# A change to a kernel

A Trainium2 kernel in Tile. Each change is traced through the code before it is run; then its result is given, and at the end why.

## The inputs

From the reference program:

~~~python
D_MODEL = 1024
BATCH = 1
SEQ = 256
DEPTH = 2
N_A = DEPTH // 2
N_B = DEPTH - N_A
N_META = 16
POOL_WINDOWS = (2, 4, 8, 16)
N_POOL_GROUPS = len(POOL_WINDOWS)
POOL_GROUP_DIM = D_MODEL // N_POOL_GROUPS
MAX_WINDOW = max(POOL_WINDOWS)
N_HEADS = 8
QK_NOPE_DIM = 128
QK_ROPE_DIM = 64
V_HEAD_DIM = 128
Q_LORA_RANK = 384
KV_LORA_RANK = 256
ROPE_THETA = 10000.0
ATTN_SCALE = (QK_NOPE_DIM + QK_ROPE_DIM) ** -0.5
Q_BLOCK = 128
N_EXPERT_GROUPS = 4
EXPERTS_PER_GROUP = 8
N_EXPERTS = N_EXPERT_GROUPS * EXPERTS_PER_GROUP
TOP_K_IN_GROUP = 2
D_EXPERT = 256
MOE_GROUP_ROWS = 256
RMS_EPS = 1e-6
NEG_INF = -1e30
D_FF = 2816
NORM_EPS = 1e-6
NSA_HEADS = 8
NSA_KV_HEADS = 2
NSA_GROUP = NSA_HEADS // NSA_KV_HEADS
NSA_HEAD_DIM = 64
CMP_BLOCK = 32
CMP_STRIDE = 16
SEL_BLOCK = 64
SEL_TOPK = 16
WINDOW = 512
FORCE_SCORE = 1e4
SSD_HEADS = 16
SSD_HEAD_DIM = 64
SSD_D_INNER = SSD_HEADS * SSD_HEAD_DIM
SSD_GROUPS = 2
SSD_STATE = 128
SSD_CONV = 4
SSD_CHUNK = 128
SSD_NORM_EPS = 1e-5
def setup_inputs(seed=0):
    out = dict(first_inputs(seed))
    for name, value in second_inputs(seed + 1).items():
        if name != "x":
            out[name + "_2"] = value
    return out
def setup_inputs(seed=0):
    import zlib
    import numpy as np
    out = dict(_drawn_inputs(seed))
    spreads = {}
    factors = {'b_q_norm': 3.362,
     'router_g_bias': 3.202,
     'a_cmp_pe_k_2': 191.128,
     'a_cmp_pe_v_2': 8.0,
     'c_w1_2': 8.0,
     'c_w2_2': 8.0,
     'c_ln_b_2': 5.739,
     'c_k_k_2': 7.438}
    for name, (base, spread) in spreads.items():
        noise = np.random.default_rng([zlib.crc32(name.encode()), seed]).standard_normal(out[name].shape)
        drawn = base * np.exp(spread * noise) if base else spread * noise
        out[name] = __import__('jax').numpy.asarray(drawn.astype(out[name].dtype))
    for name, factor in factors.items():
        out[name] = (out[name] * factor).astype(out[name].dtype)
    return out
~~~

## The kernel

This version passes the check below. Parts that the changes do not touch are left out, as marked.

~~~python
import math
from contextlib import ExitStack, contextmanager
from itertools import zip_longest
import numpy as np
import concourse.bass as bass
import concourse.tile as tile
from concourse import mybir
F32 = mybir.dt.float32
R32 = mybir.dt.float32r
BF16 = mybir.dt.bfloat16
I32 = mybir.dt.int32
AF = mybir.ActivationFunctionType
OP = mybir.AluOpType
AX = mybir.AxisListType
PSUM = bass.MemoryType.PSUM
P = 128
D = 1024
S = 256
# ... lines 19 to 61 left out
def tables():
    i = np.arange(P)
    inv = 10000.0 ** (-np.arange(0, 64, 2, dtype=np.float32) / np.float32(64))
# ... lines 65 to 82 left out
    same = (i[:, None] // 64) == (i[None, :] // 64)
# ... lines 84 to 189 left out
def setup(tc, st, I):
    c = Ctx()
    c.tc, c.nc, c.I = tc, tc.nc, I
    nc = c.nc
    c.cst = st.enter_context(tc.tile_pool(name="cst", bufs=1))
# ... lines 195 to 197 left out
    c.ones = c.cst.tile([P, P], F32, name="ones")
# ... lines 199 to 204 left out
    c.halves, c.half = [], 0
# ... lines 206 to 208 left out
def ring(c, n):
    with c.tc.tile_pool(name=f"ring{len(c.places)}", bufs=1) as p:
# ... lines 211 to 225 left out
def bank(c):
    c.n += 1
    c.turn += 1
    i = c.rot[c.turn % len(c.rot)]
    return c.ps.tile([P, 512], F32, tag=f"ps{i}", name=f"p{c.n}")
@contextmanager
def kept(c, n):
    rot, out = c.rot, []
    for i in rot[-n:]:
        def f(i=i):
            c.n += 1
            return c.ps.tile([P, 512], F32, tag=f"ps{i}", name=f"p{c.n}")
        out.append(f)
    c.rot = rot[:-n]
    yield out
    c.rot = rot
def weave(source, most):
    live, now, n = [], 0.0, 0
    while True:
# ... lines 245 to 253 left out
        now = max(now, e[0])
# ... lines 255 to 266 left out
def halves(c, n):
    with c.tc.tile_pool(name=f"hl{c.n}", bufs=1, side="right") as p:
# ... lines 269 to 279 left out
    c.last = [c.nc.scalar.activation(h[:, :n], w[:, o:o + n], AF.Copy),
              c.nc.vector.tensor_tensor(l[:, :n], w[:, o:o + n], h[:, :n], op=OP.subtract)]
# ... lines 282 to 289 left out
        self.c, self.name, self.K, self.nb, self.free = c, name, K, K * M, free
# ... lines 291 to 330 left out
    def first(self, outs, src, two=2):
# ... lines 332 to 395 left out
class Squares:
    def __init__(self, c, pool, K, name="sum"):
        self.c, self.pool, self.K, self.name, self.k = c, pool, K, name, 0
    def add(self, x, stay=False):
# ... lines 400 to 413 left out
    def done(self, pool, fill=None):
# ... lines 415 to 425 left out
def warm(c, n, after):
    b = bank(c)
    one = c.ones.bitcast(BF16)
    with c.tc.issue_after(after.ins):
        for _ in range(n):
# ... lines 431 to 433 left out
def parts(c, h, l, x, scale=None):
# ... lines 435 to 439 left out
        nc.scalar.activation(h, x, AF.Copy, scale=scale)
        nc.vector.scalar_tensor_tensor(l, x, scale, h, op0=OP.mult, op1=OP.subtract)
def pool_mixer(c, x, v):
    nc, tc = c.nc, c.tc
    tk = toks(L)
    with ExitStack() as st:
# ... lines 446 to 477 left out
        for m in range(KD):
            q = bank(c)
            for t, o, n in tk:
                r = min(144, L - o)
                b = t * 576 + m // 2 * r
                nc.tensor.matmul(q[:, o:o + r], z[:n, t, m * P:m * P + P], band[:n, b:b + r], start=t == 0, stop=t == 2,
                                 skip_group_check=True)
# ... lines 485 to 510 left out
class Route:
# ... lines 512 to 517 left out
    def chunk(self, k):
# ... lines 519 to 524 left out
        for t, o, n in self.tok:
            xk = x[:, k, o:o + n]
            nc.tensor.matmul(self.lg[:n, t], xk, c.wr[:, k], start=k == 0 and t == 0, stop=k == KD - 1,
                             skip_group_check=True)
# ... lines 529 to 535 left out
def moe(c, x, N, layer, gain, then=None, route=None):
# ... lines 537 to 539 left out
    with ExitStack() as st:
# ... lines 541 to 553 left out
        with ExitStack() as s2:
# ... lines 555 to 581 left out
            eight = lambda t: t.rearrange("p t (g e) -> p t g e", g=4)
# ... lines 583 to 593 left out
            def pair():
                em = q.tile([P, T, NE], F32, name="em")
                e = eight(lg[:, :, 4:])
                for i in range(2):
                    m = mx[:, i]
                    nc.vector.tensor_reduce(m, e, axis=AX.X, op=OP.max)
                    yield
                    nc.vector.tensor_tensor(eight(E[:, i]), e, m[:, :, :, None].to_broadcast([P, T, 4, 8]),
                                            op=OP.is_equal)
                    yield
                    w = E[:, i].rearrange("p t (g e) -> p (t g) e", g=4)
                    yield from first_of(c, q, w, w, 8, f"e{i}")
                    if i == 0:
                        nc.vector.scalar_tensor_tensor(eight(em), eight(E[:, 0]), -3.3e38, e, op0=OP.mult, op1=OP.add)
                        e = eight(em)
                        yield
# ... lines 610 to 615 left out
            pr = bank(c)
# ... lines 617 to 654 left out
        def experts(lp, weights=None):
            G = 256
            for gg in range(NG // 2):
# ... lines 658 to 669 left out
                for k in range(KD):
                    xT.append(lp.tile([P, G], F32, name="xT", bufs=XT))
                    pg = bank(c)
# ... lines 673 to 681 left out
                for g in (2 * gg, 2 * gg + 1):
                    so = g % 2 * P
                    po = bank(c)
# ... lines 685 to 698 left out
                    pt = bank(c)
# ... lines 700 to 705 left out
                    for nh in range(2):
                        py = bank(c)
# ... lines 708 to 722 left out
                    for k in range(KD):
                        pz = bank(c)
                        nc.tensor.matmul(pz[:, :N], y[k // 4][:, k % 4 * P:k % 4 * P + P], sc, start=True, stop=True)
                        nc.vector.tensor_tensor(x[:, k], x[:, k], pz[:, :N], op=OP.add)
        with tc.tile_pool(name="exp", bufs=1) as lp:
# ... lines 728 to 736 left out
        more = nc.values_load(nr[:1, :1], min_val=0, max_val=8)
        with tc.For_i(0, more, 1):
            with tc.tile_pool(name="exs", bufs=1) as lp:
# ... lines 740 to 744 left out
            with tc.tile_pool(name="exq", bufs=1) as lp:
# ... lines 746 to 753 left out
def rope(c, p, out, raw, N, o, rows=P, name="rp"):
    nc = c.nc
    pr = bank(c)
# ... lines 757 to 769 left out
def mla(c, x, v, d, dq):
    nc, tc = c.nc, c.tc
    H = 8
    scale = 192.0 ** -0.5
    with ExitStack() as st:
# ... lines 775 to 786 left out
        with tc.tile_pool(name="proj", bufs=1) as q:
            def two(x, gain, n):
# ... lines 789 to 840 left out
        with tc.tile_pool(name="att", bufs=1) as q:
# ... lines 842 to 872 left out
            def head(hd):
# ... lines 874 to 889 left out
                for b in range(2):
                    n = NM + P + b * P
                    qs = slice(b * P, b * P + P)
                    pt = bank(c)
# ... lines 894 to 901 left out
                po = bank(c)
# ... lines 903 to 985 left out
        self.g = p.tile([P, KD], F32, name="pg")
# ... lines 987 to 1000 left out
        t = p.tile([P, S], F32, name="pt", bufs=4)
# ... lines 1002 to 1037 left out
def ffn(c, x, prev, d, wdn, gpre, gpost, then=None):
    nc, tc = c.nc, c.tc
    with ExitStack() as st:
# ... lines 1041 to 1049 left out
        for m in range(NF):
            pg = bank(c)
# ... lines 1052 to 1056 left out
            elif m == 1:
                pg = pn
# ... lines 1059 to 1074 left out
def run(*gens):
    todo = list(gens)
# ... lines 1077 to 1079 left out
def nsa_ssd(c, x, prev, v, d, then=None):
    nc, tc = c.nc, c.tc
    with ExitStack() as st:
# ... lines 1083 to 1100 left out
        with ExitStack() as s1:
# ... lines 1102 to 1110 left out
            R = []
            kcv = {}
            def tokens(t, n, out):
                pt = bank(c)
# ... lines 1115 to 1147 left out
            def cols(a, b):
                late = None
                n = 0
                for m in range(a, b):
                    if m == 0:
                        two, one = bank(c), bank(c)
# ... lines 1154 to 1169 left out
            def compress(i):
# ... lines 1171 to 1175 left out
                nc.scalar.activation(kp[64:, 0, :S - 1], kc[:64, 1:], AF.Copy)
                nc.scalar.activation(kp[:64, 1], kc[64:], AF.Copy)
                nc.vector.tensor_copy(kp[64:, 1, :S - 1], kc[64:, 1:])
                bt = q.tile([P, 16, 2, 15], F32, name="bt")
                for h in range(2):
                    for u in range(2):
                        a = kp[:, h, 16 * u:16 * u + 240].rearrange("p (c w t) -> p w c t", w=8, t=2)[:, :, :, 0]
                        e = pe[:, i, 8 * u:8 * u + 8, None].to_broadcast([P, 8, 15])
# ... lines 1184 to 1196 left out
                po = bank(c)
                if i == 0:
                    for h in range(2):
                        nc.tensor.matmul(po[64 * h:64 * h + 64, :15], w2[:64, 0], hs[:64, 15 * h:15 * h + 15],
                                         start=True, stop=True)
                    nc.vector.tensor_copy(kcm[:, :15], po[:, :15])
                else:
                    for g in range(4):
                        for h in range(2):
                            nc.tensor.matmul(po[32 * g:32 * g + 15, 64 * h:64 * h + 64], hs[:64, 15 * h:15 * h + 15],
                                             w2[:64, 1], start=True, stop=True)
                    for g in range(4):
                        nc.vector.tensor_copy(vcm[32 * g:32 * g + 15], po[32 * g:32 * g + 15, :P])
                yield 1, 0
            def rest():
                yield from cols(21, 27)
                yield from compress(0)
                yield from compress(1)
                yield from cols(27, 31)
            run(cols(0, 21))
            with tc.tile_pool(name="ssd", bufs=1) as q2:
                run(*ssd(c, q2, xc, zs, gdt, v, mh[:, 4:], ml[:, 4:]), rest())
        with ExitStack() as s1:
            h = Normed(c, x, v["n03"], 1.0)
            s1.enter_context(halves(c, 1))
            q = s1.enter_context(tc.tile_pool(name="nsa", bufs=1))
            part = q.tile([P, KD, S], F32, name="part")
            def outer():
                d = Dense(c, "w_outs", 8, KD)
                for m in range(KD):
# ... lines 1227 to 1231 left out
                    nc.scalar.activation(part[:, m], ps, AF.Copy)
# ... lines 1233 to 1238 left out
def nsa(c, q, qf, kf, vt, gdt, kcm, vcm, oh, ol):
    nc = c.nc
    gt = q.tile([P, 2, 24], F32, name="gt")
    nc.scalar.activation(gt, gdt[:, :, :24], AF.Tanh, scale=0.5)
# ... lines 1243 to 1247 left out
    def compressed(b):
        pk = [bank(c), bank(c)]
        for h in range(8):
            rw = slice(64 * (h // 4), 64 * (h // 4) + 64)
# ... lines 1252 to 1257 left out
        for g in range(2):
            pv = pk[g][:, :64].rearrange("p (h n) -> p h n", h=4)[:, :, :15]
            nc.vector.scalar_tensor_tensor(sv[:, 4 * g:4 * g + 4], pv, 0.125,
                                           ca[:, b:b + 1, :15].to_broadcast([P, 4, 15]), op0=OP.mult, op1=OP.add)
        m = q.tile([P, 8], F32, name="cmx", bufs=2)
        nc.vector.tensor_reduce(m, sv, axis=AX.X, op=OP.max)
        nc.vector.tensor_tensor(sv, sv, m[:, :, None].to_broadcast([P, 8, 15]), op=OP.subtract)
        nc.scalar.activation(sv, sv, AF.Exp)
        nc.vector.tensor_tensor(sv, sv, cm[:, b:b + 1, :15].to_broadcast([P, 8, 15]), op=OP.mult)
        nc.vector.tensor_reduce(m, sv, axis=AX.X, op=OP.add)
# ... lines 1268 to 1270 left out
        nc.vector.tensor_tensor(sv, sv, m[:, :, None].to_broadcast([P, 8, 15]), op=OP.mult)
        yield 1.7, 4
        pt = bank(c)
        for g in range(2):
            nc.tensor.transpose(pt[:, g * P:g * P + P], s[:, 4 * g:4 * g + 4].rearrange("p h n -> p (h n)"), c.ident)
        nc.vector.tensor_copy(pcT[:, :, b * P:b * P + P], pt[:, :S].rearrange("p (g t) -> p g t", g=2))
        yield 0.3, 0
    def heads(i):
        pT, sc = {}, {}
        for kv in range(2):
            h = 4 * kv + i
            rw = slice(64 * kv, 64 * kv + 64)
            for b in range(2):
# ... lines 1284 to 1289 left out
                nc.vector.scalar_tensor_tensor(s, ps[:, :2 * n].rearrange("p (r n) -> p r n", r=2), 0.125,
                                               c.t["mask"][:, None, L - n:].to_broadcast([P, 2, n]), op0=OP.mult,
                                               op1=OP.add)
                m = q.tile([P, 4], F32, name="am", bufs=6)
                nc.vector.tensor_reduce(m[:, :2], s, axis=AX.X, op=OP.max, negate=True)
                for br in range(2):
                    nc.scalar.activation(s[:, br], s[:, br], AF.Exp, bias=m[:, br:br + 1],
# ... lines 1297 to 1304 left out
        for kv in range(2):
            t = pT[kv] = q.tile([P, 2, 2, S], F32, name="pT", bufs=3)
            for b in range(2):
                n = P * (b + 1)
                pt = bank(c)
                for br in range(2):
                    for u in range(b + 1):
                        o = (br * (b + 1) + u) * P
                        nc.tensor.transpose(pt[:, o:o + P], sc[kv, b][:, br, u * P:u * P + P], c.ident)
                nc.scalar.activation(t[:, :, :b + 1, b * P:b * P + P],
                                     pt[:, :2 * n].rearrange("p (r u t) -> p r u t", r=2, u=b + 1), AF.Copy)
                yield 0.2 + 0.2 * b, 0.3
        yield 0, 1
        po = bank(c)
        for kv in range(2):
            o = po[64 * kv:64 * kv + 64, :S]
            t = pT[kv]
            vs = slice(64 * kv, 64 * kv + 64)
# ... lines 1323 to 1325 left out
            rc = slice(32 * i, 32 * i + 15)
            nc.tensor.matmul(o, vcm[rc, vs], pcT[rc, kv], start=False, stop=True)
        parts(c, oh[:, i], ol[:, i], po[:, :S])
        yield 3.4, 0
    def first():
        yield from compressed(0)
        yield from compressed(1)
        yield from heads(0)
        yield from heads(2)
    def second():
        yield from heads(1)
        yield from heads(3)
    return first(), second()
SG, CE = 3, 2
def ssd(c, q, xc, zs, gdt, v, oh, ol):
# ... lines 1341 to 1351 left out
    def steps():
# ... lines 1353 to 1356 left out
        nc.vector.tensor_tensor(u, gdt[:, :, 32:], rowv[:, 0:1].to_broadcast([P, 2, H]), op=OP.add)
# ... lines 1358 to 1360 left out
        nc.scalar.activation(dt, dt, AF.Ln, bias=1.0)
# ... lines 1362 to 1365 left out
        nc.vector.scalar_tensor_tensor(da, dt, -1.0, ea[:, None, :].to_broadcast([P, 2, H]), op0=OP.mult, op1=OP.mult)
# ... lines 1367 to 1372 left out
        nc.tensor.matmul(pc[:, :H], c.t["after"], da[:, 0], start=True, stop=True)
# ... lines 1374 to 1376 left out
        for g in range(2):
            nc.tensor.transpose(pb[:, g * P:g * P + P], xc[:, 8 + g, :P], c.ident)
        nc.scalar.activation(bt, pb[:, :S].rearrange("p (g n) -> p g n", g=2), AF.Copy)
# ... lines 1380 to 1385 left out
        nc.vector.tensor_tensor(cb, pcb.rearrange("p (g k t) -> p g k t", g=2, k=2),
                                c.t["upto"][:, None, None, :].to_broadcast([P, 2, 2, P]), op=OP.mult)
        ready.append(1)
        yield 1.2, 0
    def group(g):
# ... lines 1391 to 1393 left out
        else:
            yield from steps()
        hs = slice(8 * g, 8 * g + 8)
        xd = q.tile([P, 2, 8, 64], F32, name="xd", bufs=2)
        for k in range(2):
            pt = bank(c)
            for j in range(4):
                nc.tensor.transpose(pt[:, j * P:j * P + P], xc[:, 4 * g + j, k * P:k * P + P], c.ident)
            nc.vector.tensor_tensor(xd[:, k], pt.rearrange("p (h e) -> p h e", h=8),
                                    dt[:, k, hs, None].to_broadcast([P, 8, 64]), op=OP.mult)
            yield 0.5, 0.2
        xdd = q.tile([P, 8, 64], F32, name="xdd", bufs=2)
        nc.gpsimd.tensor_tensor(xdd, xd[:, 0], dec[:, hs, None].to_broadcast([P, 8, 64]), op=OP.mult)
        sT = q.tile([P, 8, 64], F32, name="sT", bufs=2)
        for k in range(2):
# ... lines 1409 to 1411 left out
            for i in range(2):
                pr = bank(c)
                for j in range(4):
                    h = 8 * g + 4 * i + j
                    nc.tensor.matmul(pr[:, j * P:j * P + P], da[:, k, h:h + 1].to_broadcast([P, P]), c.t["upto"],
                                     start=True, stop=True)
                a = sg[:, 4 * i:4 * i + 4]
                for j in range(4):
                    h = 8 * g + 4 * i + j
                    nc.vector.tensor_scalar(a[:, j], pr[:, j * P:j * P + P], cs[:, k, h:h + 1], 0.0, op0=OP.subtract,
                                            op1=OP.min)
                nc.scalar.activation(a, a, AF.Exp)
                (nc.gpsimd if i else nc.vector).tensor_tensor(a, a, cb[:, g, k:k + 1].to_broadcast([P, 4, P]),
                                                              op=OP.mult)
                if k:
                    e = ce[:, 4 * i:4 * i + 4]
                    nc.scalar.activation(e, pr.rearrange("p (j t) -> p j t", j=4), AF.Exp)
                    (nc.vector if i else nc.gpsimd).tensor_tensor(
                        e, e, xc[:, 10 + g, None, P:].to_broadcast([P, 4, P]), op=OP.mult)
                yield 0.9, 0.4
            if k == 0:
                pst = bank(c)
                nc.tensor.matmul(pst, bt[:, g], xdd.rearrange("p h e -> p (h e)"), start=True, stop=True)
                nc.scalar.activation(sT, pst.rearrange("p (h e) -> p h e", h=8), AF.Copy)
            yield 0.9 * (1 - k), 2.5
            for i in range(2):
                py = bank(c)
                for j in range(4):
                    w = 4 * i + j
                    o = py[64 * (j % 2):64 * (j % 2) + 64, j // 2 * P:j // 2 * P + P]
# ... lines 1442 to 1444 left out
                for j in range(2):
                    m = 4 * g + 2 * i + j
                    o = xc[:, m, k * P:k * P + P]
                    nc.vector.scalar_tensor_tensor(o, o, v["dskip"][:, m:m + 1], py[:, j * P:j * P + P], op0=OP.mult,
# ... lines 1449 to 1456 left out
        for j in range(4):
            m = 4 * g + j
            nc.vector.scalar_tensor_tensor(zs[:, m], zs[:, m], v["ssdn"][:, m:m + 1], r, op0=OP.mult, op1=OP.mult)
            nc.scalar.activation(oh[:, m], zs[:, m], AF.Copy)
            nc.gpsimd.tensor_tensor(ol[:, m], zs[:, m], oh[:, m], op=OP.subtract)
# ... lines 1462 to 1464 left out
def rwkv(c, x, prev, v, d, then=None):
    nc, tc = c.nc, c.tc
    NP = KD
    with ExitStack() as st:
        p = st.enter_context(tc.tile_pool(name="rw", bufs=1))
        KR = p.tile([P, NP, 4, 2, 64], F32, name="KR")
        bb = [p.tile([P, S], F32, name="bb", bufs=NP) for _ in range(NP)]
        kt = [p.tile([P, S], F32, name="kt", bufs=NP) for _ in range(NP)]
        Vt = p.tile([P, NP, 4, 64], F32, name="Vt")
        lg = p.tile([P, 2 * D], F32, name="lg")
        ld = lg.rearrange("p (t n) -> p t n", t=2)
        gg = lg.rearrange("p (m n) -> p m n", m=NP)
        bon = p.tile([P, NP, 4], F32, name="bon")
        dc = p.tile([P, NP, 4], F32, name="dc")
        inv = p.tile([P, 2, 32, 32], F32, name="inv")
        T = p.tile([P, 32, 32], F32, name="T32")
        def xs():
            return [[p.tile([P, S], R32, name="xs", tag=f"xs{i}", bufs=NP) for i in range(2)] for _ in range(NP)]
        table(c, p, "tabr", TABR)
        ps = bank(c)
        for k in range(KD):
            prev.chunk(k)
            nc.scalar.activation(kt[k], x[:, k], AF.Square)
            for t in range(2):
                nc.tensor.matmul(ps[:, t:t + 1], kt[k][:, t * P:t * P + P], c.ones[:, :1], start=k == 0 and t == 0,
                                 stop=k == KD - 1, skip_group_check=True)
        r = spread(c, p, ps, toks(S), D, c.eps6)[:, :S]
        prev.close()
        with tc.tile_pool(name="rwp", bufs=1) as q:
            at = rwkv_in(c, p, q, x, r, v, d, KR, bb, kt, Vt, ld, gg, dc, inv, T, xs)
        o = {}
# ... lines 1496 to 1502 stand in the diff
            nc.vector.tensor_tensor(part[m], part[m], ps, op=OP.add)
            h.add(m, part[m])
        with halves(c, 2):
            dense(c, "cw_o1", 4, KD, S, lambda k: o[4 + k], ev, then=then)
    return h
def rwkv_in(c, p, q, x, r, v, d, KR, bb, kt, Vt, ld, gg, dc, inv, T, xs):
    nc = c.nc
    NP = KD
    four = lambda t: t.rearrange("p (c n) -> p c n", c=4)
    half = [slice(0, 64), slice(64, 128)]
    temp = lambda name: q.tile([P, S], F32, name=name, tag="tmp", bufs=6)
    sc = q.tile([P, 24], F32, name="sc")
    nc.vector.tensor_scalar(sc[:, :8], v["a0"], 0.5, None, op0=OP.mult)
    nc.vector.tensor_scalar(sc[:, 16:], v["ka"], 0.5, None, op0=OP.mult)
# ... lines 1517 to 1519 left out
    nc.scalar.dma_start(w0, bass.AP(tensor=w0d.tensor, offset=w0d.offset, ap=[[0, P], [1, D]]))
# ... lines 1521 to 1527 left out
    def mix(i, k, out=None, eng=nc.gpsimd):
        t = mixed(temp("xi"), i, k)
        a, b = out or [q.tile([P, S], R32, name=n, bufs=KD) for n in ("xsh", "xsl")]
        nc.scalar.activation(a, t, AF.Copy)
        eng.tensor_tensor(b, t, a, op=OP.subtract)
        return a, b
    def net(low, w, k, *srcs):
        for i in range(2):
            nc.tensor.matmul(low[:, i * S:i * S + S], w[:, (2 * k + i) * P:(2 * k + i + 1) * P], srcs[i],
                             start=k == 0 and i == 0, stop=k == KD - 1, skip_group_check=True)
# ... lines 1538 to 1540 left out
    for k in range(KD):
        nc.vector.scalar_tensor_tensor(h[:, k, 1:], x[:, k], v["n12"][:, k:k + 1], r, op0=OP.mult, op1=OP.mult)
        nc.gpsimd.tensor_tensor(xx[:, k], h[:, k, :S], h[:, k, 1:], op=OP.subtract)
        mix(2, k, xk[k], nc.vector if k % 2 else nc.gpsimd)
    sq = {}
    rn = q.tile([P, 2, NP, 2], F32, name="rn")
    with kept(c, 3) as keep:
        stat, low, lowg = [f() for f in keep]
        def ev(m, ps):
            nc.scalar.activation(kt[m], ps, AF.Copy)
            nc.scalar.activation(KR[:, m, :, 0], four(ps), AF.Copy, scale=v["kk"][:, m:m + 1])
            sq[m] = temp("ksq")
            nc.scalar.activation(sq[m], ps, AF.Square, scale=v["kk"][:, m:m + 1])
# ... lines 1554 to 1564 left out
        for m in range(NP):
# ... lines 1566 to 1579 left out
            if m == 5:
# ... lines 1581 to 1583 left out
                nc.scalar.activation(ha, low[:, S:], AF.Copy)
            if m == 6:
                hg = p.tile([P, 2, S], F32, name="hg")
                nc.scalar.activation(hg, lowg.rearrange("p (i n) -> p i n", i=2), AF.Tanh, scale=0.5)
                nc.vector.tensor_scalar(hg, hg, 0.5, 0.5, op0=OP.mult, op1=OP.add)
        headsums(NP - 1)
        nc.scalar.activation(rn, stat[:, :32].rearrange("p (t m g) -> p t m g", t=2, m=NP), AF.Sqrt)
    nc.vector.tensor_scalar(rn, rn, 1e-12, None, op0=OP.max)
    nc.vector.reciprocal(rn, rn)
    for t in range(2):
        ts = slice(t * P, t * P + P)
        for n in range(2):
            ns = slice(n * 512, n * 512 + 512)
            pw = bank(c)
            nc.tensor.matmul(pw, hw[:, ts], w2[:, ns], start=True, stop=True)
            u = q.tile([P, 512], F32, name="u", bufs=2)
            nc.vector.tensor_tensor(u, pw, w0[:, ns], op=OP.add)
            nc.scalar.activation(u, u, AF.Tanh, scale=0.5)
            e = -0.5 * math.exp(-0.5)
            nc.vector.tensor_scalar(ld[:, t, ns], u, e, e, op0=OP.mult, op1=OP.add)
    def rate(m):
        ps = bank(c)[:, :S]
        nc.tensor.matmul(ps, w2[:, D + m * P:D + m * P + P], ha, start=True, stop=True)
        t, r = temp("th"), temp("ka")
        nc.scalar.activation(t, ps, AF.Tanh, scale=0.5, bias=sc[:, m:m + 1])
        nc.vector.tensor_scalar(bb[m], t, 0.5, 0.5, op0=OP.mult, op1=OP.add)
        nc.scalar.activation(r, t, AF.Identity, scale=sc[:, 16 + m:17 + m], bias=sc[:, 8 + m:9 + m])
        nc.vector.tensor_tensor(kt[m], kt[m], r, op=OP.mult)
    def scaled(m):
        pk = bank(c)
        for t in range(2):
            for g, s in enumerate(half):
                nc.tensor.matmul(pk[s, t * P:t * P + P], rn[:, t, m, g:g + 1].to_broadcast([P, 64]), c.ident,
# ... lines 1617 to 1623 left out
        nc.scalar.activation(tv(di), cs[:, 1], AF.Exp, scale=-1.0)
        nc.scalar.activation(tv(dx), cs[:, 0], AF.Exp)
        nc.scalar.activation(KR[:, m, :, 1].rearrange("p (t u) n -> p t u n", t=2),
                             cs[:, 1].rearrange("p t (u n) -> p t u n", u=2), AF.Exp)
        kn = temp("kn")
        nc.vector.tensor_tensor(four(kn), KR[:, m, :, 0], four(pk[:, :S]), op=OP.mult)
        nc.vector.tensor_tensor(KR[:, m, :, 0], four(kn), four(dx), op=OP.mult)
        nc.gpsimd.tensor_tensor(bb[m], bb[m], kn, op=OP.mult)
        nc.vector.tensor_tensor(bb[m], bb[m], di, op=OP.mult)
        nc.gpsimd.tensor_tensor(kt[m], kt[m], di, op=OP.mult)
        nc.vector.tensor_copy(dc[:, m], KR[:, m, :, 1, 63])
    def values(d, i, t):
        ps = bank(c)[:, :S]
        ts = slice(t * P, t * P + P)
        for k in range(KD):
            a, b = d.part(2 * i + k // 4)
            ks = slice(k % 4 * S, k % 4 * S + S)
            mm3(c, ps, xv[k][0][:, ts], xv[k][1][:, ts], a[:, ks], b[:, ks], k == 0, k == KD - 1)
        for u, s in enumerate(half):
            for g in range(2):
                nc.scalar.activation(Vt[half[1 - g], 2 * i:2 * i + 2, 2 * t + u],
                                     ps[s].rearrange("p (m g i) -> p g m i", m=2, g=2)[:, g], AF.Copy)
    at = inv[:, 0]
    def gram(m):
        pg = bank(c)[:, :S]
        for j in range(4):
            for s in half:
                nc.tensor.matmul(pg[s, 64 * j:64 * j + 64], bb[m][s, 64 * j:64 * j + 64], KR[s, m, j, 0], start=True,
                                 stop=True)
        a = pg.rearrange("p (x u t) -> p u x t", x=4, u=2)
        tmp = q.tile([P, 4, 32], F32, name="gt", bufs=2)
        nc.scalar.activation(tmp, a[:, 0], AF.Copy, scale=c.t["uind"][:, 0:1])
        nc.vector.scalar_tensor_tensor(at[:, :, 4 * m:4 * m + 4].rearrange("p t x -> p x t"), a[:, 1],
                                       c.t["uind"][:, 1:2], tmp, op0=OP.mult, op1=OP.add)
    with kept(c, 4) as keep:
        pr = [f() for f in keep]
        outs = [pr[m // 2][:, m % 2 * S:m % 2 * S + S] for m in range(NP)]
        for m in range(NP):
            rate(m)
        for m in range(NP):
# ... lines 1664 to 1666 left out
        gram(NP - 1)
        invert(c, p, inv, T)
        xv = xs()
        for k in range(KD):
            if k % 2 == 0:
                w = wload(c, "cw_r", k // 2)
            hi, lo = split(c, w, k % 2 * D)
            for m in range(NP):
                ms = slice(m * P, m * P + P)
                mm3(c, outs[m], hi[:, ms], lo[:, ms], *xr[k], k == 0 and m % 2 == 0, k == KD - 1)
            mix(3, k, xv[k], nc.vector)
        for m in range(NP):
            nc.vector.tensor_tensor(KR[:, m, :, 1], four(outs[m]), KR[:, m, :, 1], op=OP.mult)
    d = Dense(c, "cw_v", KD, NP)
# ... lines 1681 to 1684 left out
    for m in range(NP):
# ... lines 1686 to 1688 left out
        nc.scalar.activation(gg[:, m], ps, AF.Copy)
    return at
def invert(c, q, inv, T):
    nc = c.nc
    n = 32
    A = inv[:, 1]
    flat = lambda t: t.rearrange("p a b -> p (a b)")
    nc.gpsimd.memset(T, 0.0)
    nc.gpsimd.memset(flat(T)[:, 0:n * n:n + 1], 1.0)
    nc.vector.transpose(flat(A), flat(inv[:, 0]))
    for s in range(n - 1):
        k = n - 1 - s
        tmp = q.tile([P, 16 * 16], F32, name="t32", bufs=1)
        tv = tmp[:, :k * (s + 1)].rearrange("p (t s) -> p t s", t=k)
        sh = [P, k, s + 1]
        getattr(nc, INVE).tensor_tensor(tv, A[:, s + 1:, s:s + 1].to_broadcast(sh), T[:, s:s + 1, :s + 1].to_broadcast(sh),
# ... lines 1705 to 1716 stand in the diff
    for g, s, o in heads:
        nc.scalar.dma_start(lng[o], bass.AP(tensor=d.tensor, offset=d.offset + 64 * g, ap=[[0, 64], [128, NP], [1, 64]]))
    epsg = q.tile([P, 1], F32, name="epsg", bufs=1)
    nc.vector.memset(epsg, 64e-5)
    gq = c.t["gq"].rearrange("p (e t) -> p e t", e=4)
    have = {"inv": 0, "front": 0, "room": 0}
    part = []
    def bonus(n):
        ps = bank(c)
        for m in range(4 * n, 4 * n + 4):
            t = q.tile([P, S], F32, name="prk", bufs=1)
            nc.vector.scalar_tensor_tensor(four(t), KR[:, m, :, 1], v["rk"][:, m:m + 1], four(kt[m]), op0=OP.mult,
                                           op1=OP.mult)
            for i in range(2):
                o = 8 * i + 2 * (m % 4)
                nc.tensor.matmul(ps[:, o:o + 2], t[:, i * P:i * P + P], c.t["hind"], start=True, stop=True)
        for u, s in enumerate(half):
            for g in range(2):
                nc.vector.tensor_copy(
                    bon[half[1 - g], 4 * n:4 * n + 4].rearrange("p m (t u) -> p u t m", u=2)[:, u],
                    ps[s, :16].rearrange("p (t m g) -> p g t m", t=2, m=4)[:, g])
    def outer(m, wait):
        ps = room()
        for k in range(4):
            mm3(c, ps, *e.block(m, k), *outs[k], k == 0, k == 3)
            if k % 2:
                yield 0.65, wait
        part.append(p.tile([P, S], F32, name="part", tag="xs0", bufs=NP))
        nc.scalar.activation(part[m], ps, AF.Copy)
    e = Dense(c, "cw_o0", 4, KD)
    def fill():
        bonus(0)
        yield 0.9, 0
        bonus(1)
        yield 0.9, 0
        while not all(k in outs for k in range(4)):
            yield 0, 1
# ... lines 1754 to 1885 stand in the diff
    def inverted():
        while have["front"] < INV:
            yield 0, 0.1
        with c.tc.issue_after(last[0].ins):
            nc.vector.transpose(inv[:, 0].rearrange("p a b -> p (a b)"), T.rearrange("p a b -> p (a b)"))
            nc.vector.transpose(inv[:, 1], T.rearrange("p t s -> p s t"))
        have["inv"] = 1
    more = [fill(), inverted()]
    def source():
        if more:
# ... lines 1896 to 1908 stand in the diff
        weave(source, 8)
    return part
def body(tc, I, out):
    with ExitStack() as st:
        c = setup(tc, st, I)
        x = block1(c)
        v = second(c, st)
        gu = {(l, i): Dense(c, f"gu{l}{i}", KD, 2 * NF) for l in range(2) for i in (1, 2)}
        win = Dense(c, "w_in", KD, 31)
        gu[0, 1].ahead(AHEAD)
        n = lambda l, i: v[f"n{l}{i}"]
        x = x[:, :, NM:]
        h = Final(c, x, v["final"])
        h = ffn(c, x, h, gu[0, 1], "dn01", n(0, 0), n(0, 1), win)
        h = nsa_ssd(c, x, h, v, win, gu[0, 2])
# ... lines 1924 to 1933 left out
def kernel(**inputs):
    import concourse.bacc as bacc
    from concourse.bass_utils import run_bass_kernel_spmd
# ... lines 1937 to 1949 left out
    return np.ascontiguousarray(y.transpose(2, 1, 0).reshape(1, S, D))
~~~

## The check

Each version is built for the chip and then run in the instruction-level simulator with its race detector on. The run must end, and the outputs must be finite and agree with the reference within bounds. A version can fail by a data race, a semaphore race, a deadlock, NaN or inf, wrong values, a read of memory that it has not written, or a refusal by the build. The simulator fills memory that was never written with NaN and refuses most reads of bytes that still belong to an earlier tile. Tile gives a tile its slot at its first write; tiles of one tag take their slots in the order in which the code first writes them, while other ready work may be reordered; a deadlock over slots is found when the kernel is built.

## Change 1, to the kernel above

~~~diff
--- before.py
+++ after.py
@@ -1496,7 +1496,7 @@
         def result(m):
             o[m] = [p.tile([P, S], R32, name=f"o{n}", tag=n, bufs=NP) for n in ("bb", "kt")]
             return o[m]
-        with tc.tile_pool(name="rec", bufs=3) as q:
+        with tc.tile_pool(name="rec", bufs=LIVE) as q:
             part = rwkv_rec(c, p, q, v, at, KR, bb, kt, Vt, gg, bon, dc, inv, T, o, result)
         h = Normed(c, x, v["n13"], 1.0)
         def ev(m, ps):
@@ -1705,12 +1705,18 @@
                                 op=OP.mult)
         getattr(nc, INVE).tensor_tensor(T[:, s + 1:, :s + 1], T[:, s + 1:, :s + 1], tv, op=OP.subtract)
     return T
-PACE, INV = 1.0, 2
+PACE, INV, LIVE, BKB = 1.0, 1, 2, 1
+DUM = (1, 1, 1, 2)
+def idle(c, b, n):
+    one = c.ones.bitcast(BF16)
+    for _ in range(n):
+        c.nc.tensor.matmul(b[:, 2 * P:], one[:, :P], one, start=True, stop=True, skip_group_check=True)
 def rwkv_rec(c, p, q, v, at, KR, bb, kt, Vt, gg, bon, dc, inv, T, outs, result):
     nc = c.nc
     NP, NC = KD, 4
     four = lambda t: t.rearrange("p (c n) -> p c n", c=NC)
     half = [slice(0, 64), slice(64, 128)]
+    one = lambda name: four(p.tile([P, S], F32, name=name, tag="xs1", bufs=NP))
     heads = [(h, half[h], half[1 - h]) for h in range(2)]
     lng = q.tile([P, NP, 64], F32, name="lng", bufs=1)
     d = c.I["lngrow"]
@@ -1754,132 +1760,165 @@
         for m in range(KD):
             yield from outer(m, PACE)
     sub = lambda e: gq[:, None, 2 * e:2 * e + 2].to_broadcast([P, NC, 2, 64])
-    def pair(m):
-        bk = q.tile([P, NC, 2, 64], F32, name="bk")
-        W1 = q.tile([P, NC, 2, 2, 64], F32, name="W1")
-        X = q.tile([P, NC, 2, 64], F32, name="X")
+    NJ = NC - 1
+    def quad(n):
+        ms = (2 * n, 2 * n + 1)
+        two = slice(2 * n, 2 * n + 2)
+        bk = q.tile([P, 2, NC, 2, 64], F32, name="bk", bufs=BKB)
+        W1 = q.tile([P, 2, NC, 2, 2, 64], F32, name="W1")
+        X = q.tile([P, 2, NC, 2, 64], F32, name="X")
+        G = q.tile([P, 2, NC, 2, 64], F32, name="G")
+        BK = q.tile([P, 2, 2, NJ, 64], F32, name="BK")
+        dg = q.tile([P, 2 * NJ, 64], F32, name="dg")
         for h, s, o in heads:
-            nc.scalar.activation(bk[s, :, h], four(bb[m][s]), AF.Copy)
-            nc.vector.tensor_copy(bk[s, :, 1 - h], four(kt[m][s]))
-            nc.vector.tensor_copy(X[o, :, h], Vt[o, m])
-            nc.scalar.activation(W1[s, :, h], KR[s, m], AF.Copy)
-            nc.vector.memset(X[s, 0, h], 0.0)
-        yield 0, 1.5
-        G = q.tile([P, NC, 2, 64], F32, name="G")
+            nc.gpsimd.tensor_tensor(dg[s].rearrange("p (i j) n -> p i j n", i=2),
+                                    c.ident[s, None, None, s].to_broadcast([64, 2, NJ, 64]),
+                                    dc[s, two, :NJ, None].to_broadcast([64, 2, NJ, 64]), op=OP.mult)
+        dg = dg.rearrange("p (i j) n -> p i j n", i=2)
+        for i, m in enumerate(ms):
+            for h, s, o in heads:
+                nc.scalar.activation(bk[s, i, :, h], four(bb[m][s]), AF.Copy)
+                nc.vector.tensor_copy(bk[s, i, :, 1 - h], four(kt[m][s]))
+        yield 0, 1.0
+        for i, m in enumerate(ms):
+            for h, s, o in heads:
+                pg = bank(c)
+                for j in range(NC):
+                    nc.tensor.matmul(pg[:, j * P:j * P + P], bk[s, i, j].rearrange("p i n -> p (i n)"),
+                                     KR[s, m, j].rearrange("p e n -> p (e n)"), start=True, stop=True)
+                pg = pg.rearrange("p (j e t) -> p j e t", j=NC, e=2)
+                nc.vector.tensor_tensor(G[s, i], pg[s], sub(0)[s], op=OP.mult)
+                last[:] = [nc.vector.tensor_tensor(W1[o, i, :, h], pg[o], sub(1)[o], op=OP.mult)]
+                yield 0.9, 0
+        for i, m in enumerate(ms):
+            pt = bank(c)
+            for h, s, o in heads:
+                for j in range(NJ):
+                    a = (h * NJ + j) * 64
+                    nc.tensor.matmul(pt[:, a:a + 64], bk[s, i, j].rearrange("p i n -> p (i n)"), dg[s, i, j],
+                                     start=True, stop=True)
+            nc.scalar.activation(BK[:, i].rearrange("p h j n -> p (h j n)"), pt[:, :2 * NJ * 64], AF.Copy)
         for h, s, o in heads:
-            pg = bank(c)
-            for j in range(NC):
-                nc.tensor.matmul(pg[:, j * P:j * P + P], bk[s, j].rearrange("p i n -> p (i n)"),
-                                 KR[s, m, j].rearrange("p e n -> p (e n)"), start=True, stop=True)
-            pg = pg.rearrange("p (j e t) -> p j e t", j=NC, e=2)
-            nc.vector.tensor_tensor(G[s], pg[s], sub(0)[s], op=OP.mult)
-            last[:] = [nc.vector.tensor_tensor(W1[o, :, h], pg[o], sub(1)[o], op=OP.mult)]
-            yield 0.9, 0
-        BK = q.tile([P, 2, NC, 64], F32, name="BK")
-        for h, s, o in heads:
-            pt = bank(c)
-            for j in range(NC):
-                nc.tensor.transpose(pt[:, j * 64:j * 64 + 64], bk[s, j].rearrange("p i n -> p (i n)"), c.ident[s, s])
-            nc.scalar.activation(BK[:, h], four(pt[:, :S]), AF.Copy)
+            nc.scalar.activation(W1[s, :, :, h].rearrange("p i j e n -> p (i j) (e n)"),
+                                 KR[s, two].rearrange("p i j e n -> p (i j) (e n)"), AF.Copy)
+            nc.gpsimd.tensor_copy(X[o, :, :, h], Vt[o, two])
         now["front"] = 0
         have["front"] += 1
         while not have["inv"]:
             yield 0, 0.5
         D2 = []
-        for i in (1, 0):
-            t = q.tile([P, NC, 2, 32], F32, name=f"D{i}", bufs=2)
-            nc.gpsimd.tensor_tensor(t, inv[:, i, :, 4 * m:4 * m + 4].rearrange("p t c -> p c t")[:, :, None].to_broadcast([P, NC, 2, 32]),
-                                    c.t["uind"][:, None, :, None].to_broadcast([P, NC, 2, 32]), op=OP.mult)
+        for e in (1, 0):
+            t = q.tile([P, 8, 2, 32], F32, name=f"D{e}", bufs=1)
+            nc.gpsimd.tensor_tensor(t, inv[:, e, :, 8 * n:8 * n + 8].rearrange("p t c -> p c t")[:, :, None].to_broadcast([P, 8, 2, 32]),
+                                    c.t["uind"][:, None, :, None].to_broadcast([P, 8, 2, 32]), op=OP.mult)
             D2.append(t.rearrange("p c u t -> p c (u t)"))
         Dr, Dt = D2
-        yield 0.5, 0.5
+        yield 0.9, 0.5
         pw = bank(c)
-        W = q.tile([P, NC, 64], F32, name="W")
+        W = [one("W") for _ in ms]
+        eight = lambda t: t.rearrange("p (c n) -> p c n", c=8)
         with c.tc.issue_after(at.ins):
-            for j in range(NC):
+            for a in range(8):
                 for h, s, o in heads:
-                    nc.tensor.matmul(pw[s, 64 * j:64 * j + 64], G[s, j, 0], Dr[s, j], start=True, stop=True)
-        nc.scalar.activation(W, four(pw[:, :S]), AF.Copy)
-        yield 0.7, 0.8
+                    nc.tensor.matmul(pw[s, 64 * a:64 * a + 64], G[s, a // NC, a % NC, 0], Dr[s, a], start=True, stop=True)
+        for i in range(2):
+            nc.scalar.activation(W[i], four(pw[:, i * S:i * S + S]), AF.Copy)
+        yield 0.9, 0.8
         pz = bank(c)
-        Tt = q.tile([P, NC, 64], F32, name="Tt")
+        Tt = q.tile([P, 8, 64], F32, name="Tt")
+        for a in range(8):
+            for h, s, o in heads:
+                nc.tensor.matmul(pz[s, 64 * a:64 * a + 64], W[a // NC][s, a % NC], Dt[s, a], start=True, stop=True)
+        nc.vector.tensor_tensor(Tt, Dt, eight(pz), op=OP.subtract)
+        yield 0.9, 0.8
+        py = banks[n % LIVE]()
         for j in range(NC):
+            pr, pz = bank(c), None
+            if j < NJ:
+                pz = bank(c)
             for h, s, o in heads:
-                nc.tensor.matmul(pz[s, 64 * j:64 * j + 64], W[s, j], Dt[s, j], start=True, stop=True)
-        nc.vector.tensor_tensor(Tt, Dt, four(pz[:, :S]), op=OP.subtract)
-        yield 0.7, 0.8
-        py = banks[m % 3]()
-        SD = None
-        for j in range(NC):
-            pr = bank(c)
+                r = slice(0, P) if j else o
+                for i in range(2):
+                    nc.tensor.matmul(pr[s, 64 * i:64 * i + 64], W1[r, i, j, h, 0], X[r, i, j, h], start=True, stop=True)
             for h, s, o in heads:
-                nc.tensor.matmul(pr[s, :64], W1[:, j, h, 0], X[:, j, h], start=True, stop=True)
-                nc.tensor.matmul(py[o, 64 * j:64 * j + 64], W1[:, j, h, 1], X[:, j, h], start=j == 0, stop=False,
-                                 skip_group_check=True)
-            R = q.tile([P, 64], F32, name="R")
-            nc.scalar.activation(R, pr[:, :64], AF.Copy, scale=-1.0)
-            yield 0.35, 0.8
+                r = slice(0, P) if j else o
+                for i in range(2):
+                    a = (i * NC + j) * 64
+                    nc.tensor.matmul(py[o, a:a + 64], W1[r, i, j, h, 1], X[r, i, j, h], start=i == j == 0, stop=False,
+                                     skip_group_check=True)
+                    if 0 < j < NJ:
+                        nc.tensor.matmul(pz[s, 64 * i:64 * i + 64], dg[s, i, j], X[s, i, j, h], start=i == 0, stop=False,
+                                         skip_group_check=True)
+            R = q.tile([P, 2, 64], F32, name="R")
+            idle(c, pr, DUM[0])
+            two2 = lambda t: t.rearrange("p (i n) -> p i n", i=2)
+            nc.scalar.activation(R, two2(pr[:, :P]), AF.Copy, scale=-1.0)
+            yield 0.7, 0.5
             pu = bank(c)
+            for i in range(2):
+                for h, s, o in heads:
+                    nc.tensor.matmul(pu[s, 64 * i:64 * i + 64], Tt[s, i * NC + j], R[s, i], start=True, stop=True)
+            idle(c, pu, DUM[1])
+            nc.vector.tensor_copy(X[half[0], :, j, 0], two2(pu[half[0], :P]))
+            nc.scalar.activation(X[half[1], :, j, 1], two2(pu[half[1], :P]), AF.Copy)
+            yield 0.25, 0.5
+            if pz is not None:
+                for h, s, o in heads:
+                    for i in range(2):
+                        nc.tensor.matmul(pz[s, 64 * i:64 * i + 64], BK[:, i, h, j], X[:, i, j, h], start=j == i == 0,
+                                         stop=True, skip_group_check=True)
+                idle(c, pz, DUM[2])
+                nc.vector.tensor_copy(X[half[0], :, j + 1, 0], two2(pz[half[0], :P]))
+                nc.scalar.activation(X[half[1], :, j + 1, 1], two2(pz[half[1], :P]), AF.Copy)
             for h, s, o in heads:
-                nc.tensor.matmul(pu[s, :64], Tt[s, j], R[s], start=True, stop=True)
-            nc.vector.tensor_copy(X[half[0], j, 0], pu[half[0], :64])
-            nc.scalar.activation(X[half[1], j, 1], pu[half[1], :64], AF.Copy)
-            yield 0.2, 0.8
-            if j < NC - 1:
-                pz = bank(c)
-                for h, s, o in heads:
-                    nc.tensor.matmul(pz[s, :64], BK[:, h, j], X[:, j, h], start=True, stop=True)
-                new = q.tile([P, 64], F32, name="SD")
-                for h, s, o in heads:
-                    ST = X[s, j + 1, h]
-                    if j:
-                        nc.vector.scalar_tensor_tensor(ST, pz[s, :64], dc[s, m, j:j + 1], SD[s], op0=OP.mult, op1=OP.add)
-                    else:
-                        nc.vector.tensor_scalar(ST, pz[s, :64], dc[s, m, j:j + 1], None, op0=OP.mult)
-                    if j < NC - 2:
-                        nc.gpsimd.tensor_scalar(new[s], ST, dc[s, m, j + 1:j + 2], None, op0=OP.mult)
-                SD = new
-            for h, s, o in heads:
-                nc.tensor.matmul(py[o, 64 * j:64 * j + 64], G[s, j, 1], X[s, j, h], start=False, stop=True,
-                                 skip_group_check=True)
-            yield 0.35, 0.8
+                for i in range(2):
+                    a = (i * NC + j) * 64
+                    nc.tensor.matmul(py[o, a:a + 64], G[s, i, j, 1], X[s, i, j, h], start=False, stop=True,
+                                     skip_group_check=True)
+            yield 0.5, 0.5
         return py
-    def norm(m, py):
-        bv = q.tile([P, NC, 64], F32, name="bv", bufs=2)
-        nc.gpsimd.tensor_tensor(bv, Vt[:, m], bon[:, m, :, None].to_broadcast([P, NC, 64]), op=OP.mult)
-        yv = four(py[:, :S])
-        stt = q.tile([P, NC, 6], F32, name="bst")
-        mv = q.tile([P, NC, 2], F32, name="bmv")
-        rs = q.tile([P, NC], F32, name="brs")
-        nb = q.tile([P, NC], F32, name="bnb")
-        for j in range(NC):
+    def norm(n, py):
+        ms = (2 * n, 2 * n + 1)
+        two = slice(2 * n, 2 * n + 2)
+        bv = [one("bv") for _ in ms]
+        for i, m in enumerate(ms):
+            nc.gpsimd.tensor_tensor(bv[i], Vt[:, m], bon[:, m, :, None].to_broadcast([P, NC, 64]), op=OP.mult)
+        yv = py.rearrange("p (c n) -> p c n", c=8)
+        stt = q.tile([P, 8, 6], F32, name="bst")
+        mv = q.tile([P, 8, 2], F32, name="bmv")
+        rs = q.tile([P, 8], F32, name="brs")
+        nb = q.tile([P, 8], F32, name="bnb")
+        for j in range(8):
             nc.vector.bn_stats(stt[:, j], yv[:, j])
-        for j in range(NC):
+        for j in range(8):
             nc.vector.bn_aggr(mv[:, j], stt[:, j])
         nc.scalar.activation(rs, mv[:, :, 1], AF.Sqrt, bias=epsg)
         yield 0, 2.0
         nc.vector.reciprocal(rs, rs)
         nc.vector.scalar_tensor_tensor(nb, mv[:, :, 0], -1.0, rs, op0=OP.mult, op1=OP.mult)
-        z = q.tile([P, NC, 64], F32, name="z", bufs=2)
-        for j in range(NC):
-            nc.scalar.activation(z[:, j], yv[:, j], AF.Identity, scale=rs[:, j:j + 1], bias=nb[:, j:j + 1])
-        nc.gpsimd.tensor_tensor(z, z, lng[:, m:m + 1].to_broadcast([P, NC, 64]), op=OP.mult)
-        nc.vector.tensor_tensor(z, z, bv, op=OP.add)
+        z = [one("z") for _ in ms]
+        for j in range(8):
+            nc.scalar.activation(z[j // NC][:, j % NC], yv[:, j], AF.Identity, scale=rs[:, j:j + 1], bias=nb[:, j:j + 1])
+        for i, m in enumerate(ms):
+            nc.gpsimd.tensor_tensor(z[i], z[i], lng[:, m:m + 1].to_broadcast([P, NC, 64]), op=OP.mult)
+            nc.vector.tensor_tensor(z[i], z[i], bv[i], op=OP.add)
         yield 0, 3.0
         po = bank(c)
-        for j in range(NC):
-            for h, s, o in heads:
-                nc.tensor.matmul(po[s, 64 * j:64 * j + 64], z[o, j], c.ident[o, o], start=True, stop=True)
-        t = q.tile([P, S], F32, name="yg", bufs=2)
-        nc.vector.scalar_tensor_tensor(t, po[:, :S], v["lnb"][:, m:m + 1], gg[:, m], op0=OP.add, op1=OP.mult)
-        a, b = result(m)
-        nc.scalar.activation(a, t, AF.Copy)
-        nc.gpsimd.tensor_tensor(b, t, a, op=OP.subtract)
-        yield 0.4, 0
-    done, todo = [], list(range(NP))
+        for i, m in enumerate(ms):
+            for j in range(NC):
+                for h, s, o in heads:
+                    a = (i * NC + j) * 64
+                    nc.tensor.matmul(po[s, a:a + 64], z[i][o, j], c.ident[o, o], start=True, stop=True)
+            t = q.tile([P, S], F32, name="yg", bufs=2)
+            nc.vector.scalar_tensor_tensor(t, po[:, i * S:i * S + S], v["lnb"][:, m:m + 1], gg[:, m], op0=OP.add, op1=OP.mult)
+            a, b = result(m)
+            nc.scalar.activation(a, t, AF.Copy)
+            nc.gpsimd.tensor_tensor(b, t, a, op=OP.subtract)
+            yield 0.4, 0
+    done, todo = [], list(range(NP // 2))
     now = {"front": 0, "pairs": 0}
     def whole(m):
-        py = yield from pair(m)
+        py = yield from quad(m)
         now["pairs"] -= 1
         done.append(norm(m, py))
     last = []
@@ -1896,13 +1935,13 @@
             return more.pop(0)
         if done:
             return done.pop(0)
-        if todo and not now["front"] and now["pairs"] < 3:
+        if todo and not now["front"] and now["pairs"] < LIVE:
             now["front"] = 1
             now["pairs"] += 1
             return whole(todo.pop(0))
     c.rot = c.rot[:3] + c.rot[4:] + c.rot[3:4]
-    with kept(c, 4) as banks:
-        rooms = banks[3]()
+    with kept(c, LIVE + 1) as banks:
+        rooms = banks[LIVE]()
         def room():
             have["room"] = 1 - have["room"]
             return rooms[:, have["room"] * S:have["room"] * S + S]
~~~

### Trace

1. Hunks in order.
- `rec` pool: `bufs` goes from 3 to `LIVE` = 2.
- Constants: `INV` 2 to 1; new `idle`, which writes dummy matmuls into `b[:, 2 * P:]`.
- `one`: [P, S] tiles in pool `p`, tag `xs1`, `bufs=NP` = 8, shared with `xs()`.
- `pair` becomes `quad(n)`, two values of m per call. `bk`, `W1`, `X`, `G` double. New `dg`; `BK` is now a matmul by `dg`. The memset of `X` and the `SD` chain go. Banks `pr`, `pz`, `pu`, `py`, `pt`.
- `norm`: eight chunks over a whole `py`; `bv`, `z` from `one`; both m share `po`.
- `source`/`kept`: 4 quads, at most 2 live, 3 kept banks instead of 4.

2. Is `idle` legal? `c.ones` is [P, P] F32, so the BF16 view is [128, 256]. The stationary operand is `one[:, :P]`, the moving one has 256 columns, and the output `b[:, 256:]` of a 512-column bank has 256 columns. Shapes agree, and the values are 128.0, finite, in columns that `pr[:, :P]`, `pu[.., :P]`, `pz[.., :P]` never read.

3. Does the `start=True` of `idle` break a sum? The Trainium skill, "PSUM — Partial Sum Buffer", states that such a matmul clears the written-bits, not the data, over the bank. In `pr` and `pu` every real matmul has `start=True, stop=True` and precedes `idle`. In `pz`, `idle(c, pz, DUM[2])` follows the last `BK` matmul. No accumulation comes after it in any of the three.

4. Flags in `pz`. At j=0 the `dg` matmul is skipped (`0 < j < NJ`); `start=j == i == 0` is true for i=0 of each head, on partitions 0-63 and then 64-127; i=1 finds columns 64:128 clear and overwrites. At j=1, 2 the `dg` matmul starts at i=0, i=1 overwrites, and the `BK` matmuls add with `start` false. At j=3 `pz` is None. In `py`, `start=i == j == 0` clears partitions `o` once per head; each column block a = (4i + j)·64 is overwritten by the `W1` matmul and added to by the `G` matmul. Last block: 448:512.

5. Arithmetic of the state. Old: ST(j+1) = dc_j·(BKᵀX) + dc_j·ST(j). `dg[s, i, j]` is `ident[s, s]` times `dc[s, m, j]` per partition, a diagonal. `matmul(pt, bk[s, i, j], dg[s, i, j])` gives bkᵀ·diag(dc), [128, 64], so `BK` carries dc on its column, the output partition of `pz`. The `dg` matmul gives dc·X[s, i, j, h]. It is issued before `pu` overwrites `X[s, :, j, h]` with U, so it reads the state. The sum matches the old one. `pt[:, :384]` holds 2·3·64 columns, equal to `BK[:, i]`.

6. The removed `memset(X[s, 0, h])`: who reads those bytes? At j=0 `r = o`, so `pr` and `py` read only `W1[o]` and `X[o]`, written by the `sub(1)` product and the `Vt` copy. The `BK` and `G` matmuls at j=0 read `X[s, i, 0, h]` after the `pu` copies fill it. No unwritten read remains.

7. Row tiles in `pt`. The loop is `pt = bank(c)` then `for h, s, o in heads` with `bk[s, i, j]` as stationary operand. Head 0 contracts over SBUF rows 0-63 and writes all 128 partitions of `pt`, columns 0:192. Head 1 contracts over rows 64-127 and writes all 128 partitions of the same bank, columns 192:384. The old code took `pt = bank(c)` inside the head loop, one bank per row tile; `compressed` does likewise with `pk = [bank(c), bank(c)]`.

8. Does anything order the two? The Trainium skill, "TensorE: Matmul & The Clock Gate", states that matmuls on distinct row groups run concurrently, starting a few ns apart. The PSUM page states that different row tiles may not reach one bank at once, that software must synchronise them, and that such writes, of one tiling mode, into one bank × quadrant raise a collision. Tile gives two TensorE instructions queue order only. Trips for n=0, i=0: (h0, j2) at columns 128:192 from rows 0-63 is followed directly by (h1, j0) at columns 192:256 from rows 64-127, both on all four quadrants. The inputs `bk` and `dg` were consumed or written earlier, so no wait lies between them. This is a PSUM bank conflict, met in the first quad and in all eight `pt` banks.

9. Other banks for the same pattern. In `pw`, `pz` (Tt), `pu`, `po`, and `pr` at j=0, the two row tiles write partitions 0-63 and 64-127, different quadrants. In `pz` at j≥1, 64-row `dg` matmuls and 128-row `BK` matmuls share quadrants, but the latter wait on the `pu` copies into `X`, which depend on later matmuls. `idle` (128 rows) follows 64-row matmuls directly in `pu`; its rows overlap theirs, so they are not distinct row groups, and the Trainium skill does not say more.

10. Bank rotation. With 3 kept, 5 banks rotate if PSUM has eight tags. `pz` is now held from the top of trip j across two yields. One trip takes `pr`, `pz`, `pu`; a second quad takes up to three more, and `norm` one. If five `bank(c)` calls fall between the first write of `pz` and its `BK` matmuls, the new tile of that tag waits for a release that needs later work: a possible slot deadlock. After `pz` come own `pu` (1), the other quad's `pr`, `pz`, `pu` (4), then `po` (5). The order is set in `weave`, whose lines are left out.

11. Tag `xs1`, 8 slots. `xv[k][1]` holds all eight until `values` ends in `rwkv_in`, before the first `W`. A quad takes 2 `W`, released after the Tt matmuls; a `norm` takes 4. One norm and two quads need at most 8, and `W` frees early. `bk` with one slot is guarded by `now["front"]`, cleared only after the last `bk` read is issued. `D0` with one slot spans two yields and `D1` one; a second front takes over 4.6 units of yields before its own D write. `py` of quad n+2 reuses the kept bank of `norm(n)`, and `source` pops `done` before `todo`.

12. Space per partition: `W1` 2×8 KiB, `X` and `G` 2×4 KiB each, `BK` 2×3 KiB, `dg` 2×1.5 KiB, `bk` 4 KiB, `Tt` 2×2 KiB, D 4 KiB: about 53 KiB against about 42 KiB before, with `W`, `bv`, `z` moved to existing slots. The total cannot be formed.

13. Weighing. The values trace correctly and no unwritten read was found. A slot deadlock (step 10) or a lack of space (step 12) would come at build time, but both rest on unseen lines. The conflict in `pt` follows from printed lines and recurs in every quad. The forecast is a data race, as a PSUM bank conflict between two row tiles in `pt`.

Verdict before the run: it fails with a data race (chance of passing: 22 in 100).

### Result

The version failed with a data race.

~~~text
PsumBankConflict: PSUM bank conflict (core 0): PE WRITE(p990_18205) and the earlier PE WRITE(p990_18205) both use PSUM bank 7, partitions 0-31, and nothing orders them: the earlier instruction is PE instruction #9393 and engine PE is only synchronized with PE instructions through #9382. PSUM collision: two Tensor Engine matmuls from different row tiles (stationary operands at SBUF partitions 0 and 64, tiling mode 64x128) write the same PSUM bank quadrant (partitions 0-127 and 0-127) without ordering. The PE array runs different row tiles of one tiling mode concurrently; on trn2 this is NRT error 1004 (PSUM_COLLISION) at 4 or more fp32 columns per matmul and silently wrong sums at 1-2 columns.
Prior Instruction I-18208 :  PE Matmult out=[dt.float32@p990_18205_set+128:[[512, 128], [1, 64]]] in=[dt.float32@dg_18137_set+320:[[384, 64], [1, 64]], dt.float32@bk_18132_set+768:[[1024, 64], [1, 128]]] start_tensor_calc=True stop_tensor_calc=True tile_size=(64, 128) tile_position=(0, 0) 
Current Instruction I-18209 :  PE Matmult wait:S[Pool_49]>=293 out=[dt.float32@p990_18205_set+192:[[512, 128], [1, 64]]] in=[dt.float32@dg_18137_set+24768:[[384, 64], [1, 64]], dt.float32@bk_18132_set+66048:[[1024, 64], [1, 128]]] start_tensor_calc=True stop_tensor_calc=True tile_size=(64, 128) tile_position=(64, 0) 
~~~

## Trying a fix

Steps 7 and 8 found this fault. The earlier write, columns 128:192 of `p990`, is head 0 at j=2 from rows 0-63; the current write, columns 192:256, is head 1 at j=0 from rows 64-127. A repair can give each row tile of `pt` its own bank.

~~~diff
--- before.py
+++ after.py
@@ -1791,12 +1791,13 @@
                 last[:] = [nc.vector.tensor_tensor(W1[o, i, :, h], pg[o], sub(1)[o], op=OP.mult)]
                 yield 0.9, 0
-        for i, m in enumerate(ms):
+        for h, s, o in heads:
             pt = bank(c)
-            for h, s, o in heads:
+            for i in range(2):
                 for j in range(NJ):
-                    a = (h * NJ + j) * 64
+                    a = (i * NJ + j) * 64
                     nc.tensor.matmul(pt[:, a:a + 64], bk[s, i, j].rearrange("p i n -> p (i n)"), dg[s, i, j],
                                      start=True, stop=True)
-            nc.scalar.activation(BK[:, i].rearrange("p h j n -> p (h j n)"), pt[:, :2 * NJ * 64], AF.Copy)
+            nc.scalar.activation(BK[:, :, h].rearrange("p i j n -> p i (j n)"),
+                                 pt[:, :2 * NJ * 64].rearrange("p (i n) -> p i n", i=2), AF.Copy)
         for h, s, o in heads:
             nc.scalar.activation(W1[s, :, :, h].rearrange("p i j e n -> p (i j) (e n)"),
~~~

Each `pt` now takes six matmuls of one row tile, both values of i, in 384 columns. A quad still calls `bank(c)` twice there, so rotation and space stay as in the version that built. In `py` at j=0 the `W1` and `G` matmuls also use opposite row tiles on one quadrant, but the `R` copy waits for `idle` in `pr`, issued after the `W1` matmuls, and should order them. A later race or wrong values remain the risk. Chance of passing: 80 in 100.

The patched version passed the check.

The run confirms that one bank per row tile in `pt` ends the reported race, and that the build, `weave` order and values hold in the simulator; the patched version was not run on a chip. The patch cures the fault and gives up no part of the change: `BK`, `dg`, both values of i and the two `bank(c)` calls stay. For `py` at j=0, the run agrees with the forecast that the two row tiles are ordered.

## Why change 1 failed

The Trainium skill, "PSUM — Partial Sum Buffer", gives the rule: matmuls from different row tiles of one tiling mode must not write one bank quadrant unordered, even at disjoint columns. The passing kernel was safe because it took `pt = bank(c)` inside the head loop. By the message and that page, a chip is harmed when the writes overlap: 64 columns per matmul give error 1004.

The trace in hindsight. Steps 7 and 8 decided it, naming the reported heads and columns. Step 8 placed the pair at i=0, but the reported pair is at i=1: the `bk` offsets are 768 = 512 + 2·128 and 66048 = 64·1024 + 512, and the `dg` offsets are 320 = 5·64 and 24768 = 64·384 + 3·64.

For the reported pair, "no wait lies between them" in step 8 does not hold: I-18209 carries `wait:S[Pool_49]>=293`, which orders it against Pool, not against I-18208. Whether the pair at i=0 has such a wait is not printed.

Step 11 is false in "a second front takes over 4.6 units of yields before its own D write": the first values sum to 0 + 4·0.9 = 3.6, and 4.6 exactly with the 1.0 wait.

Step 2 is false in "the values are 128.0" if `c.ones` holds fp32 1.0: its BF16 view then alternates 0 and 1.0, so the outputs are 0 or 128.0, still finite. Step 12 miscounts the old space: the same tiles took 43 KiB, and 50 KiB with `W`, `bv` and `z`.

Step 10 is false for j=0 in "held from the top of trip j": the `dg` matmul is skipped there, so `pz` is first written, and gets its slot, at the `BK` matmul after both yields.

Step 9 passed over `py` at j=0, where the `W1` and `G` matmuls of one head use opposite row tiles on the same quadrants; the copies into `R` and `X` lie between them. Steps 10 and 11 rested on left-out `weave` lines, step 12 on an unformed total. The build succeeded, so neither slot deadlock nor lack of space occurred. The patched version keeps the `idle`, `pz` and rotation lines, which clears steps 3 to 6 and 9 in the simulator only.

To carry over. When a change swaps or merges loops around a PSUM bank allocation, list for each bank the partitions of the stationary operand and the output partitions of every matmul. Matmuls from different row tiles of one tiling mode that write the same quadrants need separate banks or an order between them, even at disjoint columns; a wait through another engine's result, as for `py` at j=0, is such an order.
